# A change to a kernel

A Trainium2 kernel in raw Bass. Each change is traced through the code before it is run; then its result is given, and at the end why.

## The inputs

From the reference program:

~~~python
D_MODEL = 1024
BATCH = 1
SEQ = 256
DEPTH = 2
CTX_LEN = 256
GRID_W = 64
N_BRANCH = 3
BRANCH_W = D_MODEL // 2
RET_HEADS = 4
RET_DK = BRANCH_W // RET_HEADS
DIFF_HEADS = 4
DIFF_DV = BRANCH_W // DIFF_HEADS
DIFF_DQK = DIFF_DV // 2
MLP_GROUPS = 4
MLP_GW = BRANCH_W // MLP_GROUPS
CHUNK = 128
RET_CHUNK = 128
Q_BLOCK = 128
ROPE_BASE = 10000.0
EPS = 1e-6
KV_SIZES = (BRANCH_W, BRANCH_W, BRANCH_W, BRANCH_W)
REST_SIZES = (BRANCH_W,) * 7 + (N_BRANCH * D_MODEL,)
IN_SIZES = KV_SIZES + REST_SIZES
KV_COLS = 4 * BRANCH_W
IN_COLS = KV_COLS + 7 * BRANCH_W + N_BRANCH * D_MODEL
HEAD_DIM = 64
SB_HEADS = 8
FOX_HEADS = 8
DSA_HEADS = 8
DSA_KV_HEADS = 2
DSA_GROUP = DSA_HEADS // DSA_KV_HEADS
IDX_HEADS = 4
IDX_DIM = 64
BRANCH_WIDTH = SB_HEADS * HEAD_DIM
D_FF = 4 * D_MODEL
ROPE_THETA = 500000.0
ROT_DIM = HEAD_DIM // 4
TOPK_MAX = 256
NORM_EPS = 1e-6
COL_TOTAL = sum(COL_SIZES)
COL_SPLITS = tuple(sum(COL_SIZES[:i + 1]) for i in range(len(COL_SIZES) - 1))
def setup_inputs(seed=0):
    out = dict(first_inputs(seed))
    for name, value in second_inputs(seed + 1).items():
        if name != "x":
            out[name + "_2"] = value
    return out
def setup_inputs(seed=0):
    import zlib
    import numpy as np
    out = dict(_drawn_inputs(seed))
    spreads = {}
    factors = {'diff_lambda_k': 4.013, 'g_mix_2': 2.68, 'g_final_2': 2.712}
    for name, (base, spread) in spreads.items():
        noise = np.random.default_rng([zlib.crc32(name.encode()), seed]).standard_normal(out[name].shape)
        drawn = base * np.exp(spread * noise) if base else spread * noise
        out[name] = jnp.asarray(drawn.astype(out[name].dtype))
    for name, factor in factors.items():
        out[name] = (out[name] * factor).astype(out[name].dtype)
    return out
~~~

## The kernel

This version passes the check below. Parts that the changes do not touch are left out, as marked.

~~~python
import math
from contextlib import ExitStack, contextmanager
import numpy as np
import concourse.bass as bass
from concourse import mybir
F32, F32R, BF16, I32 = mybir.dt.float32, mybir.dt.float32r, mybir.dt.bfloat16, mybir.dt.int32
ACT, ALU, AX = mybir.ActivationFunctionType, mybir.AluOpType, mybir.AxisListType
P = 128
D = 1024
S = 256
TT = S // P
KT = D // P
CH = 512
SLAB_K = 2
MODZ, MODW, MODN = 8, 3, 256
SLOTS = 4
DEPTH = 2
# ... lines 18 to 56 left out
    rows, cols = (np.arange(S) // 64).astype(np.float32), (np.arange(S) % 64).astype(np.float32)
# ... lines 58 to 61 left out
        both = np.stack([np.cos(ang), np.sin(ang)], axis=1).astype(np.float32)
# ... lines 63 to 100 left out
def build(nc, g, out):
# ... lines 102 to 111 left out
    with ExitStack() as ctx:
# ... lines 113 to 115 left out
        whi = sb("whi", [P, SLOTS, SLAB_K, CH], F32R)
        wlo = sb("wlo", [P, SLOTS, SLAB_K, CH], F32R)
# ... lines 118 to 129 left out
        gfin = sb_at("gfin", [P, D], F32, zb + 24576)
# ... lines 131 to 146 left out
        uhi_last = sb_at("uhi_last", [P, 4, S], F32R, tb + 16384)
        ulo_last = sb_at("ulo_last", [P, 4, S], F32R, tb + 20480)
# ... lines 149 to 151 left out
        junk = sb_at("junk", [P, D], F32, place["o"])
# ... lines 153 to 195 left out
        gpreT = small[:, sm_at[1]:sm_at[2]].rearrange("p (l k) -> p l k", l=DEPTH)
        gpostT = small[:, sm_at[2]:sm_at[3]].rearrange("p (l k) -> p l k", l=DEPTH)
        bs = small[:, sm_at[3]:sm_at[4]].rearrange("p (l a) -> p l a", l=DEPTH)
        gT = small[:, sm_at[4]:sm_at[6]].rearrange("p (a l k) -> p a l k", a=2, l=DEPTH)
        logits = small[:, sm_at[6]:sm_at[7]]
        bfg = small[:, sm_at[7]:].rearrange("p (l n) -> p l n", l=DEPTH)
        eps = sb("eps", [P, 1])
        one = sb("one", [P, 1])
        ss = sb("ss", [P, 16])
        rms = sb("rms", [P, 16])
        rstd = sb("rstd", [P, 16])
        lgt = sb("lgt", [P, 6, DEPTH * 8])
        lg = sb("lg", [P, DEPTH, 2, H1])
        reachv = sb("reachv", [P, 4, 2, H1])
        lam = sb("lam", [P, 4])
        nlam = sb("nlam", [P, DEPTH])
# ... lines 212 to 216 left out
        dev = sb("dev", [P, TT])
        rstd_sq = sb("rstd_sq", [P, TT])
        gate2 = [sb_at(f"gate2_{n}", [P, TT, CH], F32, at) for n, at in enumerate((
# ... lines 220 to 224 left out
        fg = sb("fg", [P, 3, TT, NF])
        wis = sb("wis", [P, TT, NI])
        mx8 = sb("mx8", [P, TT, 8])
        hsum = sb("hsum", [P, 2, TT, 2])
        hrec = sb("hrec", [P, 2, TT, 2])
        assert place["at"] <= nc.sbuf_usable_end, (place["at"], nc.sbuf_usable_end)
        g_banks = ctx.enter_context(nc.psum_tensor("G", [P, 4, CH], F32))
        a_banks = ctx.enter_context(nc.psum_tensor("A", [P, 4, CH], F32))
        G = [g_banks[:, i] for i in range(4)]
# ... lines 234 to 239 stand in the diff
        OUT = [A[2], A[3]]
        STATE_BANKS = {0: [A[3], A[1]], 2: [A[2], A[3]]}
        UP = [[G[0], G[1]], [A[0], A[1]]]
        UP_PAIRS = [g_banks[:, 0:2], a_banks[:, 0:2]]
        UP_SUM = [pair[:, :, 0:S] for pair in UP_PAIRS]
        squares_hi, squares_lo = (uhi, uhi_last), (ulo, ulo_last)
        DOWN = [[A[2], A[3]], [G[2], G[3]]]
        def squares_of(j, n):
            return UP[j][n].rearrange("p (b s) -> p b s", b=2) if j < 2 else UP_SUM[n]
# ... lines 249 to 256 left out
        gate_copied, squared = sem("gate_copied"), sem("squared")
        raw_full = [sem(f"raw_full{i}") for i in range(SLOTS)]
        hi_ready, lo_ready, weights_used = sem("hi_ready"), sem("lo_ready"), sem("weights_used")
# ... lines 260 to 269 left out
        rms_ready, norm_ready, h_turned, h_high, h_split = (sem(n) for n in (
            "rms_ready", "norm_ready", "h_turned", "h_high", "h_split"))
        rstd_ready = sem("rstd_ready")
        tile_turned = sem("tile_turned")
        ss_ready, x_updated, x_closed = sem("ss_ready"), sem("x_updated"), sem("x_closed")
        var_ready, dev_ready, topk_step = sem("var_ready"), sem("dev_ready"), sem("topk_step")
# ... lines 276 to 295 left out
        last_rstd, out_scaled = sem("last_rstd"), sem("out_scaled")
        up_done, up_copied, up_summed = sem("up_done"), sem("up_copied"), sem("up_summed")
        ff_relu, ff_sq, ff_done, out_ready, out_stored = (sem(n) for n in (
# ... lines 299 to 325 left out
        def _(sp):
            w = Tally(sp)
            def slab(mat, row, col, slot, n=CH):
                sp.wait_ge(lo_ready, w(lo_ready))
                src = mat[bass.ds(row, SLAB_K * P), bass.ds(col, n)].rearrange("(k p) n -> p k n", p=P)
                sp.dma_start(raw[:, slot, :, 0:n], src).then_inc(raw_full[slot], 16)
# ... lines 332 to 338 left out
            def mod_slab():
# ... lines 340 to 347 left out
                if i < 4 * SLOTS:
                    if i >= MODZ:
                        sp.wait_ge(mod_used, w(mod_used))
                    sp.dma_start(modz[:, i % MODZ], src).then_inc(modz_full[i % MODZ], 16)
                else:
                    if i >= 4 * SLOTS + MODW:
                        sp.wait_ge(modw_used, w(modw_used))
                    sp.dma_start(modw[:, i % MODW], src).then_inc(modw_full[i % MODW], 16)
            sp.dma_start(cT[:].rearrange("p k a -> p (k a)"), g["p_cond"]).then_inc(cond_in, 16)
# ... lines 357 to 363 left out
            def merge(wb, wo, row_b, row_o):
# ... lines 365 to 367 left out
                for s0 in (0, 2):
                    for n in range(D // CH):
                        for s in range(2):
                            slab(wo, row_o + (s0 + s) * SLAB_K * P, n * CH, 2 * n + s)
            for n, (is_x, l, full) in enumerate(PASSES):
                if full:
                    if n == 0:
                        first_chunks()
                    for c, col in enumerate([RK, RQ, DKc, DQ, RV, DV] + LATE):
                        if n == 0 and c < 3:
                            continue
                        for s in range(SLOTS):
                            slab(flat["w_in"], l * D + s * SLAB_K * P, col, s)
# ... lines 381 to 389 left out
            for l in range(DEPTH):
# ... lines 391 to 396 left out
                merge(flat["w_branch_2"], flat["w_out_2"], l * 3 * W, l * D)
                def down(row):
                    for n in range(D // CH):
                        for s in range(2):
                            slab(flat["w_down_2"], row + s * SLAB_K * P, n * CH, 2 * n + s)
                chunk(flat["w_up_2"], l * D, 0)
                with w.loop(FF // CH - 1, {lo_ready.name: 2 * SLOTS}) as i:
                    chunk(flat["w_up_2"], l * D, i * CH + CH)
                    down(l * FF + i * CH)
# ... lines 406 to 418 stand in the diff
            pool.memset(wlo[:].bitcast(F32), 0.0).then_inc(lo_ready, SLOTS)
            def low_chunk(n):
                for s in range(SLOTS):
                    pool.wait_ge(hi_ready, w(hi_ready))
                    pool.tensor_tensor(wlo[:, s, :, 0:n], raw[:, s, :, 0:n], whi[:, s, :, 0:n].bitcast(F32), ALU.subtract)\
                        .then_inc(lo_ready, 1)
            def low_chunks(count):
                with w.loop(count, {hi_ready.name: SLOTS}) as i:
                    low_chunk(CH)
            low_chunks((slabs - DEPTH * LAYER_SLABS) // SLOTS + 1)
            for l in range(DEPTH):
                low_chunk(NARROW)
                low_chunk(NARROW)
                low_chunks(LAYER_SLABS // SLOTS - 2 - (1 if l == DEPTH - 1 else 0))
        @block.scalar
        def _(act):
# ... lines 435 to 438 left out
            def split(slot, n=CH):
                act.wait_ge(raw_full[slot], w(raw_full[slot], 16))
                act.activation(whi[:, slot, :, 0:n], raw[:, slot, :, 0:n], ACT.Copy).then_inc(hi_ready, 1)
            def split_chunk_but_last(n=CH, beside=None):
                for s in range(SLOTS - 1):
                    act.wait_ge(weights_used, w(weights_used))
                    split(s, n)
                    if beside is not None:
                        beside(s)
            def evacuate(p, dst, func, scale=None, n=CH, beside=None):
                split_chunk_but_last(n, beside)
                for t in range(TT):
                    act.wait_ge(projected, w(projected))
                    act.activation(dst[t], G[2 * p + t][:, 0:dst[t].shape[-1]], func, scale=1.0 if scale is None else scale[t])\
                       .then_inc(evacuated, 1)
                split(SLOTS - 1, n)
                if beside is not None:
# ... lines 456 to 460 left out
            def late_slab(n, dst, banks, scale=None, func=ACT.Copy):
                c, s = divmod(n, SLOTS)
                if s < SLOTS - 1:
                    act.wait_ge(weights_used, w(weights_used))
                else:
                    for t in range(TT):
                        act.wait_ge(late_projected, w(late_projected))
                        act.activation(dst[c][t], banks[t][:], func, scale=1.0 if scale is None else scale[t])\
                           .then_inc(late_evacuated, 1)
                split(s)
            def pair_counts(n_chunks):
                d = {weights_used.name: 3 * n_chunks, projected.name: TT * n_chunks}
# ... lines 473 to 475 left out
            def norm(src):
                for t in range(TT):
                    ins = act.activation(junk[:], src[:, t], ACT.Square, accum_out=ss[:, t:t + 1])
                    link(ins)
                act.activation(rms[:, 0:TT], ss[:, 0:TT], ACT.Sqrt, bias=eps[:], scale=1.0 / D).then_inc(rms_ready, 1)
            def turned_high(scale, shift, banks=HB, quarters=range(4), high=h_pairs[0]):
                for q in quarters:
                    act.wait_ge(h_turned, w(h_turned))
                    for k in range(2 * q, 2 * q + 2):
                        part = banks[q][:, (k % 2) * S:(k % 2 + 1) * S]
                        if shift is None:
                            ins = act.activation(high[q][:, k % 2], part, ACT.Copy, scale=scale(k))
                        else:
                            ins = act.activation(high[q][:, k % 2], part, ACT.Identity, scale=scale(k), bias=shift(k))
# ... lines 490 to 492 left out
                turned_high(lambda k: modT[:, 1, k, a:a + 1], lambda k: modT[:, 0, k, a:a + 1], HB_FIRST if n == 0 else HB_EDGE,
                            quarters, (h_ctx_pairs if n == 2 else h_pairs)[0])
            def copy_turned(dsts, scales):
                for n, (dst, scale) in enumerate(zip(dsts, scales)):
                    act.wait_ge(turned, w(turned))
                    act.activation(dst, A[n % 4][:, 0:dst.shape[-1]], ACT.Copy, scale=scale).then_inc(turned_copied, 1)
            def split_high(dsts, bank=0):
                for n, dst in enumerate(dsts, bank):
                    act.wait_ge(split_turned, w(split_turned))
# ... lines 502 to 507 stand in the diff
                act.wait_ge(squared, w(squared))
                if n == 0:
                    act.activation(dev[:, t:t + 1], part, ACT.Identity, scale=1.0 / D, bias=eps[:]).then_inc(dev_ready, 1)
                else:
                    act.wait_ge(dev_ready, w(dev_ready))
                    act.activation(rms[:, t:t + 1], part, ACT.Sqrt, scale=1.0 / D, bias=dev[:, t:t + 1]).then_inc(rms_ready, 1)
            def branch(u):
                act.wait_ge(weights_used, w(weights_used))
                split(2 * (u % 2))
                act.wait_ge(branch_out, w(branch_out, TT))
                split(2 * (u % 2) + 1)
            def close_by_column(ready, edge):
                for n in range(D // CH):
                    act.wait_ge(weights_used, w(weights_used))
                    split(2 * n)
                    if n == 1:
                        edge()
                    act.wait_ge(ready, w(ready, TT))
                    split(2 * n + 1)
            def merge(more, in_first, final=False, beside=None, first=0, edge=None):
                for u in range(first, 6):
# ... lines 529 to 531 left out
                    if beside is not None:
                        beside(u)
                for s in range(SLOTS):
                    if s == 2:
                        split_high(two_kt(hhi)[2:4], 2)
                    act.wait_ge(weights_used, w(weights_used))
                    split(s)
                if final:
# ... lines 540 to 542 left out
                    act.activation(rms[:, 15:16], eps[:], ACT.Sqrt)
                if final:
                    for t in range(TT):
                        for n in range(D // CH):
                            if t == TT - 1:
                                act.wait_ge(weights_used, w(weights_used))
# ... lines 549 to 558 left out
                for n in range(D // CH):
                    act.wait_ge(weights_used, w(weights_used))
# ... lines 561 to 581 left out
            def first_chunks():
# ... lines 583 to 589 left out
                for slot in range(2):
                    act.wait_ge(weights_used, w(weights_used))
                    split(slot)
                for slot in range(2, 4):
                    act.wait_ge(weights_used, w(weights_used))
# ... lines 595 to 600 left out
                for q in range(2):
                    stream_high(0, (2 + q,))
                    act.wait_ge(weights_used, w(weights_used))
                    split(q)
                for c, col in enumerate((RK, RQ, DKc)):
                    act.wait_ge(weights_used, w(weights_used))
# ... lines 607 to 611 left out
            for n, (is_x, l, full) in enumerate(PASSES):
                if n == 0:
# ... lines 614 to 616 left out
                    act.activation(lgt[:, 2], lgt[:, 1], ACT.Exp, scale=-1.0).then_inc(lg_exp, 1)
# ... lines 618 to 622 left out
                def decays(heads, l):
                    for h in heads:
# ... lines 625 to 627 left out
                        act.activation(e[:, h % 2, 1], dists[l][1], ACT.Exp, scale=lg[:, l, 1, h:h + 1]).then_inc(decay_exp, 1)
# ... lines 629 to 634 left out
                def reach(l):
                    for a in range(4):
                        for d in range(2):
                            ins = act.activation(reachv[:, a, d], lg[:, l, d], ACT.Exp,
                                                 scale=cst["reach"][:, 2 * a + d:2 * a + d + 1])
# ... lines 640 to 642 left out
                def copy_heads(g):
                    act.wait_ge(turned, w(turned))
                    dst, scale = heads_dst[g]
                    act.activation(dst.rearrange("p h s -> p (h s)"), A[g % 2][:], ACT.Copy, scale=scale).then_inc(turned_copied, 1)
# ... lines 647 to 674 left out
                def copy_states():
                    for b, bank in enumerate(STATE_BANKS[n]):
                        act.wait_ge(state_sum, w(state_sum))
                        act.activation(state[:, 2 * b:2 * b + 2].rearrange("p h d n -> p (h d n)"), bank[:], ACT.Copy,
                                       scale=DK1 ** -0.5).then_inc(state_copied, 1)
# ... lines 680 to 715 left out
                for h in range(H1):
                    for i in range(TT):
                        act.wait_ge(diff_max, w(diff_max))
                        for b in range(2):
                            ins = act.activation(e[:, i, b, 0:nk], A[2 * i + b][:, 0:nk], ACT.Exp,
                                                 bias=nmx[:, i, b:b + 1], accum_out=sums[:, i, b:b + 1])
                        ins.then_inc(diff_exp, 1)
                    if h == 1:
                        act.wait_ge(var_ready, w(var_ready))
                        act.activation(dev[:], bag[:, :, 1], ACT.Sqrt, bias=eps[:]).then_inc(dev_ready, 1)
# ... lines 726 to 733 left out
                    for t in range(TT):
                        act.wait_ge(diff_out, w(diff_out))
                        act.activation(o[:, 2, t, h * P:(h + 1) * P], G[t][:, 0:P], ACT.Copy).then_inc(diff_read, 1)
                        act.activation(rtmp[:, 2 + t, h * P:(h + 1) * P], G[t][:, 0:P], ACT.Square,
                                       accum_out=ss[:, 8 + t * H1 + h:9 + t * H1 + h]).then_inc(diff_read, 1)
# ... lines 739 to 745 left out
                act.activation(rms[:], ss[:], ACT.Sqrt, bias=eps[:], scale=1.0 / P).then_inc(rms_ready, 1)
# ... lines 747 to 795 left out
            def layer(l):
# ... lines 797 to 799 left out
                if l == 0:
                    for q in range(4):
                        act.wait_ge(h_turned, w(h_turned))
                        for k in range(2 * q, 2 * q + 2):
                            ins = act.activation(hhi[:, k, P:S], HB[q][:, k % 2 * P:(k % 2 + 1) * P], ACT.Copy,
                                                 scale=gT[:, 0, bass.ds(l, 1), k])
# ... lines 806 to 810 left out
                scale = [rstd[:, t:t + 1] for t in range(TT)]
# ... lines 812 to 814 left out
                def copy_beside(c, s):
                    for n in BESIDE.get((c, s), ()):
                        dst = t2[:, 2 * n:min(2 * n + 2, 25)].rearrange("p b s -> p (b s)")
                        act.wait_ge(turned, w(turned))
                        act.activation(dst, A[turns["n"] % 4][:, 0:dst.shape[-1]], ACT.Copy,
                                       scale=DH ** -0.5 if n // 2 in (0, 2, 4) else 1.0).then_inc(turned_copied, 1)
# ... lines 821 to 829 left out
                act.activation(fg[:, 1], fg[:, 1], ACT.Exp, scale=-1.0).then_inc(forget_exp, 1)
                act.wait_ge(forget_exp, w(forget_exp))
                act.activation(fg[:, 1], fg[:, 1], ACT.Ln, bias=one[:]).then_inc(forget_log, 1)
# ... lines 833 to 837 left out
                def softmax(i):
                    bank = PAIR[i % 2]
                    act.wait_ge(sm_max, w(sm_max))
                    for b in range(2):
                        for t, cols in enumerate((slice(0, P), slice(P, 3 * P))):
                            ins = act.activation(bank[:, b, cols], bank[:, b, cols], ACT.Exp,
                                                 bias=nmx[:, 2 * (i % 2) + t, b:b + 1], accum_out=hsum[:, i % 2, t, b:b + 1])
# ... lines 845 to 850 left out
                for i in range(PAIRS + 2):
                    if i < PAIRS:
# ... lines 853 to 856 left out
                        act.activation(own[:, 1], own[:, 0], ACT.Ln, bias=one[:]).then_inc(sb_log, 1)
# ... lines 858 to 894 left out
                if l == DEPTH - 1:
                    act.dma_start(gfin[:], g["g_final_2"].partition_broadcast(P)).then_inc(final_in, 16)
# ... lines 897 to 901 left out
                def relu_sum():
                    for n, pair in enumerate(UP_SUM):
# ... lines 904 to 909 left out
                def step(j):
                    for s in range(SLOTS - 1):
                        act.wait_ge(weights_used, w(weights_used))
# ... lines 913 to 918 left out
                    else:
                        for n, pair in enumerate(UP_PAIRS):
# ... lines 921 to 924 left out
                    for s in range(SLOTS):
                        act.wait_ge(weights_used, w(weights_used))
# ... lines 927 to 931 left out
                split(SLOTS - 1)
                step(0)
                per = {weights_used.name: 14, up_done.name: 4, up_summed.name: 4, ff_sq.name: 4}
                per |= {raw_full[s].name: 64 for s in range(SLOTS)}
                with w.loop(FF // CH // 2 - 1, per) as i:
                    step(1)
                    step(2)
                if l < DEPTH - 1:
                    close_by_column(ff_done, lambda: gained_high(0, l + 1, (0, 1)))
# ... lines 941 to 954 stand in the diff
        def _(dve):
            w = Tally(dve)
            def link(ins):
                ins.then_inc(dve_step, 1)
                dve.wait_ge(dve_step, w(dve_step))
            def norm(src):
                dve.wait_ge(rms_ready, w(rms_ready))
                link(dve.reciprocal(rstd[:, 0:TT], rms[:, 0:TT]))
                for t in range(TT):
                    dve.tensor_scalar(normed[:, t], src[:, t], rstd[:, t:t + 1], None, ALU.mult).then_inc(norm_ready, 1)
# ... lines 965 to 968 left out
            def turned_low(scale, shift, banks=HB, quarters=range(4), pairs=h_pairs):
                for q in quarters:
                    high, low = pairs[0][q], pairs[1][q]
                    dve.wait_ge(h_high, w(h_high))
                    parts = [(k, banks[q][:, (k % 2) * S:(k % 2 + 1) * S]) for k in range(2 * q, 2 * q + 2)]
                    if shift is not None:
                        for k, part in parts:
                            ins = dve.tensor_scalar(part, part, scale(k), shift(k), ALU.mult, ALU.add)
                        link(ins)
                        both = banks[q].rearrange("p (k s) -> p k s", k=2)
                        ins = dve.tensor_tensor(low, both, high.bitcast(F32), ALU.subtract)
                    else:
                        for k, part in parts:
                            ins = dve.scalar_tensor_tensor(low[:, k % 2], part, scale(k), high[:, k % 2].bitcast(F32),
                                                           ALU.mult, ALU.subtract)
                    ins.then_inc(h_split, 1)
            def token_scale():
                dve.wait_ge(rms_ready, w(rms_ready))
                dve.reciprocal(rstd[:, 0:TT], rms[:, 0:TT]).then_inc(rstd_ready, 1)
# ... lines 988 to 990 left out
            def mod_slab():
# ... lines 992 to 994 left out
                slot = (4 * SLOTS + i) % MODW
                dve.wait_ge(modw_full[slot], w(modw_full[slot], 16))
# ... lines 997 to 1021 left out
            def first_shift_scale(half):
                ks = slice(half * KT // 2, (half + 1) * KT // 2)
                rows = A[2][:, MODN:MODN + 4 * KT].rearrange("p (c k a) -> p c k a", c=2, a=2)[:, :, ks]
                bias = bmodT[:, 0, 0:2 * KT].rearrange("p (c k) -> p c k", c=2)[:, :, ks].unsqueeze(3).to_broadcast([P, 2, KT // 2, 2])
                dve.wait_ge(mod_turned, w(mod_turned))
                link(dve.tensor_tensor(modT[:, :, ks], rows, bias, ALU.add))
                dve.scalar_tensor_tensor(modT[:, 1, ks], modT[:, 1, ks], 1.0, gpreT[:, 0, ks].unsqueeze(2).to_broadcast([P, KT // 2, 2]),
                                         ALU.add, ALU.mult).then_inc(modT_ready, 1)
# ... lines 1030 to 1054 left out
            def last_residual(src):
                for t in range(TT):
                    for c in range(D // CH):
# ... lines 1058 to 1061 left out
                        dve.wait_ge(squared, w(squared))
                        ins = dve.tensor_tensor(G[2 * c + t][:], G[2 * c + t][:], gate_row[:, c * CH:(c + 1) * CH], ALU.mult)
                    link(ins)
                    dve.wait_ge(rms_ready, w(rms_ready))
# ... lines 1066 to 1074 left out
            def residual(src):
# ... lines 1076 to 1081 left out
                dve.wait_ge(rms_ready, w(rms_ready))
# ... lines 1083 to 1089 left out
            def split_low(dst_hi, dst_lo, banks=A):
                for n, (hi, lo) in enumerate(zip(dst_hi, dst_lo)):
                    dve.wait_ge(split_hi, w(split_hi))
                    dve.tensor_tensor(lo, banks[n % len(banks)][:], hi.bitcast(F32), ALU.subtract).then_inc(split_lo, 1)
# ... lines 1094 to 1103 left out
            def merge(gate, part, then_norm=None, direct=(), split=True, edge=None):
# ... lines 1105 to 1107 left out
                for u in range(6):
# ... lines 1109 to 1113 left out
                    for t in range(TT):
# ... lines 1115 to 1118 left out
                        else:
                            link(dve.tensor_tensor(bank[:], bank[:], gate(2 * b + n, t), ALU.mult))
                            dve.tensor_tensor(part(t, n), part(t, n), bank[:], ALU.add).then_inc(merged, 1)
# ... lines 1122 to 1128 left out
            dve.memset(eps[:], EPS).then_inc(eps_set, 1)
# ... lines 1130 to 1146 left out
            def other_constants():
# ... lines 1148 to 1151 left out
                dve.tensor_reduce(lam[:], dq, AX.X, ALU.add).then_inc(lam_dot, 1)
# ... lines 1153 to 1158 left out
            def angles():
# ... lines 1160 to 1167 left out
                turn = [6.28125, 0.00193500518798828125, 2 * math.pi - 6.28125 - 0.00193500518798828125]
# ... lines 1169 to 1174 left out
                dve.tensor_scalar(ang[:, 3], ang[:, 3], -1.0, math.pi / 2, ALU.mult, ALU.add).then_inc(ang_ready, 1)
# ... lines 1176 to 1181 left out
            for n, (is_x, l, full) in enumerate(PASSES):
# ... lines 1183 to 1243 left out
                if is_x:
                    for c, (col, heads, table) in enumerate(((RK, H1, rope_r), (RQ, H1, rope_r), (DKc, 2 * H1, rope_d),
                                                             (DQ, 2 * H1, rope_d))):
                        v = z[:, :, col:col + W].rearrange("p t (h c n) -> p t h c n", h=heads, c=2)
                        for t in range(TT):
# ... lines 1249 to 1257 left out
                            dve.tensor_tensor(v[:, t, :, 1], x2, s1, ALU.add).then_inc(rope_done, 1)
# ... lines 1259 to 1283 left out
                for i in range(H1 + 1):
# ... lines 1285 to 1294 left out
                    if i >= 1:
# ... lines 1296 to 1312 left out
                        if is_x:
                            part = e[:, h % 2, 1, 0:TT * P].rearrange("p (t n) -> p t n", t=TT)
                            dve.tensor_tensor(res, inner, part, ALU.add).then_inc(ret_read, 1)
# ... lines 1316 to 1325 left out
                def mix(i):
# ... lines 1327 to 1330 left out
                    dve.scalar_tensor_tensor(e[:, i % 2, 0, 0:nk], e[:, i % 2, 1, 0:nk], rsum[:, i % 2, 1:2], e[:, i % 2, 0, 0:nk],
                                             ALU.mult, ALU.add).then_inc(diff_mixed, 1)
                for h in range(H1):
# ... lines 1334 to 1348 left out
                    if h == 2:
                        dve.wait_ge(dev_ready, w(dev_ready))
# ... lines 1351 to 1356 left out
                dve.wait_ge(rms_ready, w(rms_ready))
                link(dve.reciprocal(rstd[:], rms[:]))
                link(dve.tensor_scalar(rstd[:, 8:16], rstd[:, 8:16], 1.0 - (0.8 - 0.6 * math.exp(-0.3 * l)), None, ALU.mult))
                for b, at in ((0, 0), (2, 8)):
                    ob = o[:, b].rearrange("p t (h n) -> p (t h) n", h=H1)
                    dve.tensor_tensor(ob, ob, rstd[:, at:at + 8].unsqueeze(2).to_broadcast([P, 8, P]), ALU.mult).then_inc(dve_step, 1)
# ... lines 1363 to 1392 left out
            def layer(l):
# ... lines 1394 to 1436 left out
                dve.tensor_tensor(work[:, 0:P], work[:, 0:P], causal16, ALU.add).then_inc(idx_summed, 1)
                link(dve.tensor_tensor(work[:, 2 * P:], work[:, 2 * P:], causal16, ALU.add))
                def topk_round():
                    dve.sem_inc(topk_step, 1)
# ... lines 1441 to 1443 left out
                    dve.sem_inc(topk_step, 1)
# ... lines 1445 to 1520 left out
                for c in range(D // CH):
                    for t in range(TT):
                        dve.wait_ge(out_projected, w(out_projected))
                        cols = slice(c * CH, (c + 1) * CH)
                        ins = dve.tensor_tensor(x[:, t, cols], x[:, t, cols], G[2 * c + t][:], ALU.add)
# ... lines 1526 to 1529 left out
                link(dve.tensor_tensor(rstd_sq[:], rstd[:, 0:TT], rstd[:, 0:TT], ALU.mult))
                def up_sums():
                    for n, total in enumerate(UP_SUM):
                        dve.wait_ge(up_copied, w(up_copied))
                        dve.tensor_tensor(total, total, frelu[:, n].rearrange("p (b s) -> p b s", b=2), ALU.add).then_inc(up_summed, 1)
# ... lines 1535 to 1549 left out
                        up_sums()
                        square(j)
                        squared_low(j)
                if l < DEPTH - 1:
                    for n in range(D // CH):
                        for t in range(TT):
                            ins = ff_residual(n, t)
                        ins.then_inc(x_updated, 1)
                        if n == 0:
                            gained_low(0, l + 1, (0, 1))
# ... lines 1560 to 1567 stand in the diff
                            dve.tensor_tensor(frelu[:, t], x[:, t, 0:CH], gfin[:, 0:CH], ALU.mult)
                    final(t)
            def ff_residual(n, t):
                dve.wait_ge(ff_done, w(ff_done))
                cols = slice(n * CH, (n + 1) * CH)
                return dve.scalar_tensor_tensor(x[:, t, cols], DOWN[n][t][:], rstd_sq[:, t:t + 1], x[:, t, cols],
                                                ALU.mult, ALU.add)
            def final(t):
# ... lines 1576 to 1583 stand in the diff
        def _(pe):
            w = Tally(pe)
            def product(bank, hi, lo, slot, kk, n, first, last):
                pe.matmul(bank, hi, whi[:, slot, kk, 0:n], start=first, stop=False)
                pe.matmul(bank, hi, wlo[:, slot, kk, 0:n], start=False, stop=False)
                return pe.matmul(bank, lo, whi[:, slot, kk, 0:n], start=False, stop=last)
            def slab(banks, hi, lo, s, n=CH, tiles=TT, ready=projected, fresh=False, slot=None, free=None):
                pe.wait_ge(lo_ready, w(lo_ready))
                if fresh:
                    pe.wait_ge(h_split, w(h_split))
                for t in range(tiles):
                    if free is not None:
                        pe.wait_ge(free, w(free))
                    for kk in range(SLAB_K):
                        k = s * SLAB_K + kk
                        cols = slice(t * P, (t + 1) * P)
                        ins = product(banks[t][:, 0:n], hi[s][:, kk, cols], lo[s][:, kk, cols], s if slot is None else slot, kk, n,
                                      k == 0, k == KT - 1)
                    if s == SLOTS - 1:
                        ins.then_inc(ready, 1)
                if s < SLOTS - 1:
                    ins.then_inc(weights_used, 1)
            def chunk(banks, hi, lo, n=CH, free=None, tiles=TT, ready=projected, fresh=False):
                for s in range(SLOTS):
                    if s == 0 and free is not None:
                        pe.wait_ge(free, w(free, tiles))
                    slab(banks, hi, lo, s, n, tiles, ready, fresh)
            def late_slab(n, banks):
                c, s = divmod(n, SLOTS)
                slab(banks, *h_pairs, s, ready=late_projected, free=late_evacuated if s == 0 and c > 0 else None)
            def turn_heads(blocks):
                count = (len(blocks) + 1) // 2
                for n in range(count):
                    if n >= 4:
                        pe.wait_ge(turned_copied, w(turned_copied))
                    for b, blk in enumerate(blocks[2 * n:2 * n + 2]):
# ... lines 1620 to 1655 left out
            def chunk_by_tile():
                def part(t, s):
                    for kk in range(SLAB_K):
                        k = s * SLAB_K + kk
                        cols = slice(t * P, (t + 1) * P)
# ... lines 1661 to 1670 left out
                for s in range(SLOTS - 1):
                    pe.wait_ge(h_split, w(h_split, 2 if s == 0 else 1))
                    part(1, s).then_inc(weights_used, 1)
# ... lines 1674 to 1680 left out
            def close_by_column(banks, hi, lo, k0, ready, split_waits=False):
                for n in range(D // CH):
                    for s in range(2):
                        pe.wait_ge(lo_ready, w(lo_ready))
                        if split_waits and n == 0:
                            pe.wait_ge(split_lo, w(split_lo))
                        for t in range(TT):
                            for kk in range(SLAB_K):
                                k = k0 + s * SLAB_K + kk
                                cols = slice(t * P, (t + 1) * P)
                                ins = product(banks[n][t][:], hi[:, k, cols], lo[:, k, cols], 2 * n + s, kk, CH,
                                              False, s == 1 and kk == SLAB_K - 1)
                            if s == 1:
                                ins.then_inc(ready, 1)
                        if s == 0:
# ... lines 1696 to 1704 stand in the diff
                                if split_waits and n == 0:
                                    pe.wait_ge(split_lo, w(split_lo))
                            for kk in range(SLAB_K):
                                k = k0 + s * SLAB_K + kk
                                cols = slice(t * P, (t + 1) * P)
                                ins = product(banks[n][t][:], hi[:, k, cols], lo[:, k, cols], 2 * n + s, kk, CH,
                                              False, s == 1 and kk == SLAB_K - 1)
                            if s == 1:
                                ins.then_inc(ready, 1)
                            elif t == TT - 1:
                                ins.then_inc(weights_used, 1)
                                if n == 1 and turn is not None:
                                    turn()
# ... lines 1718 to 1723 left out
            def mod_slab(bank):
# ... lines 1725 to 1728 left out
                for h in range(2):
                    for kk in range(SLAB_K):
                        at = 32 * (2 * h + kk)
                        ins = pe.matmul(bank[at:at + 32, 0:MODN], cond[:, 8 + 32 * (q * SLAB_K + kk) - 2 * c:][:, 0:32],
                                        modz[:, i % MODZ, kk, h * MODN:(h + 1) * MODN], start=i % (2 * SLOTS) == 0,
                                        stop=i % (2 * SLOTS) == 2 * SLOTS - 1, skip_group_check=True)
                ins.then_inc(mod_used, 1)
            def mod_turn(bank, src):
                turned_rows = bank[:, MODN:MODN + 4 * KT].rearrange("p (c j a) -> p j c a", j=2, a=2)
                for j in range(2):
                    ins = pe.matmul(turned_rows[:, j], src[:, j * P:(j + 1) * P], pick[:], start=True, stop=True, skip_group_check=True)
                ins.then_inc(mod_turned, 1)
            def first_chunks():
                def part(n, c, s, fresh=False):
# ... lines 1743 to 1745 left out
                    banks = (G[0:2], G[2:4], A[0:2])[c]
# ... lines 1747 to 1753 left out
                    if s < SLOTS - 1:
                        ins.then_inc(weights_used, 1)
# ... lines 1756 to 1788 left out
            def branch(u):
                b = u % 3
                for s in range(2):
                    slot = 2 * (u % 2) + s
# ... lines 1793 to 1803 left out
                    if s == 0:
                        ins.then_inc(weights_used, 1)
# ... lines 1806 to 1841 left out
            for n, (is_x, l, full) in enumerate(PASSES):
# ... lines 1843 to 1850 left out
                if n < 3:
                    pe.sem_inc(evacuated, 2 * TT)
# ... lines 1853 to 1909 left out
                elif is_x:
                    for c in range(4):
                        banks = G[2 * (c % 2):2 * (c % 2) + 2]
# ... lines 1913 to 2031 left out
            def layer(l):
                pe.sem_inc(evacuated, 2 * TT)
# ... lines 2034 to 2085 left out
                pe.matmul(OUT[1][:, P:S], part[:, 1], upto[:, 0:P], start=False, stop=True, skip_group_check=True).then_inc(cum_out, 1)
                def head_scores(i):
                    grp, p = divmod(i, PAIRS)
                    banks = [PAIR[i % 2][:, b] for b in range(2)]
# ... lines 2090 to 2108 left out
                def head_values(j):
# ... lines 2110 to 2112 left out
                    for s in range(TT):
                        for b in range(2):
# ... lines 2115 to 2118 left out
                            else:
                                ins = pe.matmul(out[rows(b), P:S], v, weights[:, b, S:3 * P], start=False, stop=True,
                                                skip_group_check=True)
                    if p % 2 == 1:
                        ins.then_inc(heads_out, 1)
                def running_sum(j):
                    bank, parts = PAIR[j % 2], tmpr[:, j % 2]
                    pe.wait_ge(sb_soft, w(sb_soft))
                    for b in range(2):
                        for n in (1, 0):
                            pe.matmul(bank[:, b, 0:3 * P], sumw[:, 0], parts[:, n, b], start=False, stop=False,
                                      skip_group_check=True)
                            ins = pe.matmul(bank[:, b, P:S], sumw[:, 1], parts[:, n, b, S:3 * P], start=False, stop=n == 0,
                                            skip_group_check=True)
# ... lines 2133 to 2183 left out
                def up(j, slabs, fresh=False):
                    for s in slabs:
# ... lines 2186 to 2188 left out
                        for f in range(CH // P):
                            part = UP[j][f // 2][:, (f % 2) * S:(f % 2 + 1) * S]
                            cols = slice(f * P, (f + 1) * P)
                            for kk in range(SLAB_K):
                                k = s * SLAB_K + kk
                                high, low = whi[:, s, kk, cols], wlo[:, s, kk, cols]
                                last = k == KT - 1 and f % 2 == 1
# ... lines 2196 to 2200 left out
                        if s < SLOTS - 1:
                            ins.then_inc(weights_used, 1)
                def up_both():
                    for s in range(SLOTS):
# ... lines 2205 to 2207 left out
                        for f in range(CH // P):
                            bank = UP_PAIRS[f // 2][:, f % 2]
                            cols = slice(f * P, (f + 1) * P)
                            for kk in range(SLAB_K):
                                k = s * SLAB_K + kk
                                pe.matmul(bank, whi[:, s, kk, cols], hparts[:, :, k], start=k == 0, stop=False, skip_group_check=True)
                                ins = pe.matmul(bank[:, 0:S], wlo[:, s, kk, cols], hhi[:, k], start=False, stop=k == KT - 1,
                                                skip_group_check=True)
                            if s == SLOTS - 1 and f % 2 == 1:
                                ins.then_inc(up_done, 1)
                        if s < SLOTS - 1:
                            ins.then_inc(weights_used, 1)
                def down(j, n):
                    for s in range(2):
# ... lines 2222 to 2224 left out
                        for t in range(TT):
                            for kk in range(SLAB_K):
                                k = s * SLAB_K + kk
                                cols = slice(t * P, (t + 1) * P)
                                ins = product(DOWN[n][t][:], squares_hi[j % 2][:, k, cols], squares_lo[j % 2][:, k, cols],
                                              2 * n + s, kk, CH, j == 0 and k == 0, False)
                        ins.then_inc(weights_used, 1)
# ... lines 2232 to 2234 left out
                    else:
                        up_both()
                    down(j, 0)
                    down(j, 1)
                up(0, (0,), True)
                turn_columns(1)
                up(0, (1, 2, 3), True)
                step(0)
                per = {lo_ready.name: 4 * SLOTS, split_lo.name: 4}
# ... lines 2244 to 2250 stand in the diff
        "diff_lambda_q", "diff_lambda_k", "w_branch_out", "w_out", "positions_2", "g_mix_2", "w_in_2", "b_forget_2",
        "w_branch_2", "w_out_2", "g_mlp_2", "w_up_2", "w_down_2", "g_final_2"]
_LARGE = ["x", "ctx", "w_mod", "w_in", "mlp_w_s", "w_branch_out", "w_out", "w_in_2", "w_branch_2", "w_out_2",
          "w_up_2", "w_down_2", "g_final_2"]
def kernel(**inputs):
    import concourse.bacc as bacc
    from concourse.bass_utils import run_bass_kernel_spmd
    nc = bacc.Bacc("TRN2", target_bir_lowering=False, num_devices=1, dynamic_dma_scratch_size=1024)
    parts, dist, head, half = constants()
# ... lines 2260 to 2268 left out
~~~

## The check

Each version is built for the chip and then run in the instruction-level simulator with its race detector on. The run must end, and the outputs must be finite and agree with the reference within bounds. A version can fail by a data race, a semaphore race, a deadlock, NaN or inf, wrong values, a read of memory that it has not written, or a refusal by the build. The simulator fills memory that was never written with NaN and refuses most reads of bytes that still belong to an earlier tile.

## Change 1, to the kernel above

~~~diff
--- before.py
+++ after.py
@@ -234,6 +234,8 @@
         A = [a_banks[:, i] for i in range(4)]
         HB = [A[2], A[3], G[2], G[3]]
         HB_EDGE = [A[2], A[3], A[2], A[3]]
+        LAST_COLS = [slice(CH, CH + 384), slice(CH + 384, D)]
+        LAST_OUT = [slice(CH, CH + 256), slice(CH + 256, D)]
         HB_FIRST = [A[0], A[1], A[3], A[2]]
         HB_OUT = [A[0], A[1], A[2], A[3]]
         PAIR = [a_banks[:, 0:2], g_banks[:, 2:4]]
@@ -406,13 +408,15 @@
                 down(l * FF + FF - CH)
             for t in range(TT):
                 for c in range(D // CH):
-                    cols = slice(c * CH, (c + 1) * CH)
+                    if c == 0 and t == TT - 1:
+                        continue
                     if c == 0:
                         sp.wait_ge(out_scaled, w(out_scaled))
-                    else:
-                        sp.wait_ge(out_ready, w(out_ready))
-                    sp.dma_start(out[0][t * P:(t + 1) * P, cols], x[:, t, cols]).then_inc(out_stored, 16)
-            sp.wait_ge(out_stored, w(out_stored, 16 * TT * (D // CH)))
+                    for cols in LAST_OUT if c == 1 and t == TT - 1 else [slice(c * CH, (c + 1) * CH)]:
+                        if c == 1:
+                            sp.wait_ge(out_ready, w(out_ready))
+                        sp.dma_start(out[0][t * P:(t + 1) * P, cols], x[:, t, cols]).then_inc(out_stored, 16)
+            sp.wait_ge(out_stored, w(out_stored, 16 * (TT * (D // CH) + 1)))
         @block.gpsimd
         def _(pool):
             w = Tally(pool)
@@ -502,6 +506,20 @@
                     act.activation(dst, A[n % 4][:], ACT.Copy).then_inc(split_hi, 1)
             def two_kt(buf, n=KT):
                 return [buf[:, 2 * q:2 * q + 2, :].rearrange("p k s -> p (k s)") for q in range(n // 2)]
+            def last_square_sums():
+                for n, cols in enumerate([slice(0, CH)] + LAST_COLS):
+                    act.wait_ge(ff_done, w(ff_done))
+                    act.wait_ge(x_closed, w(x_closed))
+                    part = ss[:, 4 + n:5 + n]
+                    act.activation(junk[:, cols], x[:, TT - 1, cols], ACT.Square, accum_out=part).then_inc(squared, 1)
+                    act.wait_ge(squared, w(squared))
+                    if n > 0:
+                        act.wait_ge(dev_ready, w(dev_ready))
+                    if n < 2:
+                        act.activation(dev[:, 1 - n:2 - n], part, ACT.Identity, scale=1.0 / D,
+                                       bias=eps[:] if n == 0 else dev[:, 1:2]).then_inc(dev_ready, 1)
+                    else:
+                        act.activation(rms[:, 1:2], part, ACT.Sqrt, scale=1.0 / D, bias=dev[:, 0:1]).then_inc(rms_ready, 1)
             def square_sum(src, t, n):
                 part = ss[:, 2 * n + t:2 * n + t + 1]
                 act.activation(junk[:, n * CH:(n + 1) * CH], src, ACT.Square, accum_out=part).then_inc(squared, 1)
@@ -941,14 +959,17 @@
                     act.wait_ge(x_updated, w(x_updated, 2))
                     return
                 for t in range(TT):
-                    for n in range(D // CH):
-                        if t == TT - 1:
-                            act.wait_ge(weights_used, w(weights_used))
+                    for n in range(D // CH if t < TT - 1 else 0):
                         act.wait_ge(ff_done, w(ff_done))
                         act.wait_ge(x_closed, w(x_closed))
                         square_sum(x[:, t, n * CH:(n + 1) * CH], t, n)
+                    if t == TT - 1:
+                        act.wait_ge(weights_used, w(weights_used, 2))
+                        last_square_sums()
                     act.wait_ge(last_rstd, w(last_rstd))
                     act.activation(x[:, t, 0:CH], frelu[:, t], ACT.Copy, scale=rstd[:, t:t + 1]).then_inc(out_scaled, 1)
+                act.wait_ge(out_scaled, w(out_scaled, TT))
+                act.dma_start(out[0][(TT - 1) * P:TT * P, 0:CH], x[:, TT - 1, 0:CH]).then_inc(out_stored, 16)
             for l in range(DEPTH):
                 layer(l)
         @block.vector
@@ -1560,8 +1581,15 @@
                     return
                 for t in range(TT):
                     for n in range(D // CH):
-                        ff_residual(n, t).then_inc(x_closed, 1)
-                        dve.wait_ge(x_closed, w(x_closed))
+                        if n == 1 and t == TT - 1:
+                            for cols in LAST_COLS:
+                                dve.wait_ge(ff_done, w(ff_done))
+                                dve.scalar_tensor_tensor(x[:, t, cols], DOWN[1][t][:, cols.start - CH:cols.stop - CH], rstd_sq[:, t:t + 1],
+                                                         x[:, t, cols], ALU.mult, ALU.add).then_inc(x_closed, 1)
+                            dve.wait_ge(x_closed, w(x_closed, 2))
+                        else:
+                            ff_residual(n, t).then_inc(x_closed, 1)
+                            dve.wait_ge(x_closed, w(x_closed))
                         if n == 0:
                             if t == 0:
                                 dve.wait_ge(final_in, w(final_in, 16))
@@ -1576,8 +1604,9 @@
                 dve.wait_ge(rms_ready, w(rms_ready))
                 dve.reciprocal(rstd[:, t:t + 1], rms[:, t:t + 1]).then_inc(last_rstd, 1)
                 dve.wait_ge(last_rstd, w(last_rstd))
-                dve.scalar_tensor_tensor(x[:, t, CH:], x[:, t, CH:], rstd[:, t:t + 1], gfin[:, CH:], ALU.mult, ALU.mult)\
-                   .then_inc(out_ready, 1)
+                for cols in LAST_OUT if t == TT - 1 else [slice(CH, D)]:
+                    dve.scalar_tensor_tensor(x[:, t, cols], x[:, t, cols], rstd[:, t:t + 1], gfin[:, cols], ALU.mult, ALU.mult)\
+                       .then_inc(out_ready, 1)
             for l in range(DEPTH):
                 layer(l)
         @block.tensor
@@ -1696,9 +1725,27 @@
                             ins.then_inc(weights_used, 1)
                             if n == 1:
                                 turn_columns(0)
-            def close_by_token(banks, hi, lo, k0, ready, split_waits=False, turn=None):
+            def close_by_token(banks, hi, lo, k0, ready, split_waits=False, turn=None, last=None):
                 for t in range(TT):
                     for n in range(D // CH):
+                        if last is not None and t == TT - 1 and n == 1:
+                            for piece in last:
+                                for s in range(2):
+                                    for kk in range(SLAB_K):
+                                        k, slot = k0 + s * SLAB_K + kk, 2 * n + s
+                                        high, low = (part[:, k, t * P:(t + 1) * P] for part in (hi, lo))
+                                        bank = banks[n][t][:, piece]
+                                        if s + kk > 0:
+                                            pe.matmul(bank, high, whi[:, slot, kk, piece], start=False, stop=True, skip_group_check=True)
+                                        elif piece is last[0]:
+                                            pe.matmul(banks[n][t][:], high, whi[:, slot, kk], start=False, stop=True)
+                                        pe.matmul(bank, high, wlo[:, slot, kk, piece], start=False, stop=True, skip_group_check=True)
+                                        ins = pe.matmul(bank, low, whi[:, slot, kk, piece], start=False, stop=True, skip_group_check=True)
+                                if piece is last[0]:
+                                    ins.then_inc(ready, 1)
+                            ins.then_inc(ready, 1)
+                            pe.sem_inc(weights_used, 1)
+                            continue
                         for s in range(2):
                             if t == 0:
                                 pe.wait_ge(lo_ready, w(lo_ready))
@@ -2244,7 +2291,10 @@
                 with w.loop(FF // CH // 2 - 1, per) as i:
                     step(1)
                     step(2)
-                (close_by_column if l < DEPTH - 1 else close_by_token)(DOWN, uhi_last, ulo_last, 0, ff_done, True)
+                if l < DEPTH - 1:
+                    close_by_column(DOWN, uhi_last, ulo_last, 0, ff_done, True)
+                else:
+                    close_by_token(DOWN, uhi_last, ulo_last, 0, ff_done, True, last=[slice(c.start - CH, c.stop - CH) for c in LAST_COLS])
             for l in range(DEPTH):
                 layer(l)
 _INS = ["x", "c", "ctx", "c_ctx", "w_mod", "b_mod", "g_pre", "g_post", "w_in", "ret_decay_logit", "mlp_w_s", "mlp_b_s",
~~~

### Trace

1. Hunks in order.
 - Constants: `LAST_COLS` = 512:896 and 896:1024; `LAST_OUT` = 512:768 and 768:1024.
 - SP tail: the store of x[:,1,0:512] is dropped, the store of x[:,1,512:] is split in two, and the final wait on `out_stored` becomes 16*5.
 - Scalar: new `last_square_sums` uses `junk`, `ss` columns 4 to 6, `dev`, `rms[:,1]`, `ff_done`, `x_closed`, `squared`, `dev_ready`.
 - Scalar tail: `weights_used` is waited by 2, and a DMA of x[:,1,0:512] is issued.
 - Vector: the last residual is split in two over `DOWN[1][1]`, and the last scaling is split by `LAST_OUT`.
 - Tensor: `close_by_token` gets `last`, with piecewise products into one bank, two `ff_done` increments and a `pe.sem_inc(weights_used, 1)`. The call site passes pieces 0:384 and 384:512.

2. Stores. SP at t=0 waits `out_scaled` 1 and stores columns 0:512, then waits `out_ready` 1 and stores 512:1024. At t=1, c=0 is skipped; c=1 waits `out_ready` 2 and 3 for 512:768 and 768:1024. That is four DMAs. The scalar queue adds one, so 5*16 = 80. Do two queues on one semaphore make a partial wait ambiguous? The only printed wait on `out_stored` is the full total, 16*(2*2+1) = 80, so no subset can meet it. The scalar DMA follows `act.wait_ge(out_scaled, w(out_scaled, TT))`, so the copy of x has completed. This closes.

3. Counts of `ff_done`. Tensor gives 1+1 for t=0, 1 for t=1 n=0, and 2 for the pieces: 5. Vector takes three through `ff_residual` and two in the piece loop: 5. Scalar takes two for t=0 and three in `last_square_sums`: 5. `x_closed` also has 3+2 increments against scalar's 2+3 waits, and vector waits 1, 1, 1, then 2. Balanced.

4. `weights_used`. The old t=1 path incremented once for each n. Now n=0 increments on a matmul and n=1 through `pe.sem_inc`. That is a sequencer step and may fire before the earlier matmul completes. Could it satisfy an older scalar wait? Before reaching it, the tensor queue has passed `lo_ready` for all four closing slabs at t=0. Those depend on scalar splits that follow the older waits. The one remaining wait asks for both increments, `w(weights_used, 2)`. No ambiguity and no cycle, because the tensor pieces wait on nothing from scalar's tail.

5. Statistics. n=0 writes `ss[:,4]` and sets `dev[:,1]` = ss/D + eps. n=1 waits `dev_ready` and sets `dev[:,0]` = ss/D + `dev[:,1]`. n=2 waits the second `dev_ready` and takes the square root with bias `dev[:,0]`. Widths 512+384+128 = 1024. Is the old `dev[:,0]` still being read? Its t=0 reader produced `rms_ready`, from which `last_rstd` came, and scalar waited `last_rstd` before t=1. Each `part` is read after a wait on `squared`. `rms[:,1:2]` is what `final(1)` reads. This closes.

6. Arithmetic of the pieces. Slots are 2 and 3, k is 0 to 3, high and low are [P,128]. For piece 0:384, s=kk=0 first multiplies high by the full 512 columns of `whi`, then adds the `wlo` and low terms on 0:384. The other three k add all three terms. For piece 384:512, s=kk=0 omits high*whi, already added by `pe.matmul(banks[n][t][:], high, whi[:, slot, kk]`, and adds the remaining terms. Every product occurs once for every column. All have start=False, so the earlier sum in the bank is kept. The sum is correct.

7. Are partial reads legal as an accumulation group? The full-width matmul has stop=True, and the later ones use `skip_group_check=True`. The Trainium skill's PSUM page allows a synchronised read of a partial sum, and start=False clears no bits. For the bytes 0:384, the increment sits on the last matmul of piece one and matmuls complete in order. The value read is final.

8. What else touches that bank during the read? `DOWN[1][1]` is `G[3]`, one 2 KiB bank. Tensor executes `if piece is last[0]: ins.then_inc(ready, 1)` and continues at once with piece two: eleven matmuls (2 for the first k, 3 for each of the other three) writing G[3][:,384:512] on all 128 partitions. Vector waits the fourth `ff_done` and reads `DOWN[1][t][:, cols.start - CH:cols.stop - CH]`, which is G[3][:,0:384] on all partitions. Is there a wait between the two? Tensor has no wait inside `for piece in last`, and vector's next `ff_done` wait comes only after the 384-column read has been issued. Nothing orders that read against the piece-two writes.

9. Do disjoint columns save it? The bytes do not overlap. The PSUM page of the Trainium skill states that a TensorE write and a VectorE read on one bank and quadrant at once raise a collision even at disjoint columns, and that the guard must be by bank and quadrant. Here all four quadrants are shared. The previous code gave `ff_done` only after the bank's last matmul, so its read of G[3] followed every write.

10. Could timing keep them apart? The eleven writes of 128 columns are issued without a pause behind the signal, and the vector read runs 384 columns, so overlap is expected if vector is already waiting. Vector has only the t=1 n=0 residual and the `frelu` product before it. The other residual reads use G[2], A[2] and A[3], whose matmuls had finished before their increments.

11. Remaining places. The two x pieces written by vector are disjoint and scalar reads each after its own `x_closed`. The last scalings follow `rms_ready`, after all squares. `gfin[:, cols]` matches x in width. Operands are SBUF or PSUM on engines that reach them, and offset 384 in fp32 is aligned. No further fault appears.

12. Weighing. Counts, sums and stores hold. The one fault is the unordered pair on bank G[3]: tensor writing columns 384:512 while vector reads 0:384. It is a PSUM bank conflict by the stated hardware rule. A detector that compares only bytes would let it through, which keeps a pass quite possible. The forecast is a failure as a data race through that bank.

Verdict before the run: it fails with a data race (chance of passing: 46 in 100).

### Result

The version failed with a data race.

~~~text
PsumBankConflict: PSUM bank conflict (core 0): DVE READ(G) and the earlier PE WRITE(G) both use PSUM bank 3, partitions 0-31, and nothing orders them: the earlier instruction is PE instruction #8643 and engine DVE is only synchronized with PE instructions through #8632.
Prior Instruction I-15556 :  PE Matmult out=[dt.float32@G_set+1920:[[2048, 128], [1, 128]]] in=[dt.float32r@whi_50_set+3968:[[4096, 128], [1, 128]], dt.float32r@ulo_last_77_set+896:[[1024, 128], [1, 128]]] start_tensor_calc=False stop_tensor_calc=True tile_size=(128, 128) tile_position=(0, 0)  update:S[ff_done]++1
Current Instruction I-6666 : DVE TensorScalarPtr wait:S[ff_done]>=8 out=[dt.float32@x_52_set+1536:[[2048, 128], [1, 384]]] in=[dt.float32@G_set+1536:[[2048, 128], [1, 384]], dt.float32@rstd_sq_129_set+1:[[2, 128], [1, 1]], dt.float32@x_52_set+1536:[[2048, 128], [1, 384]]] op0=AluOpType.mult reverse0=False op1=AluOpType.add reverse1=False apply_transpose=False is_tensor_scalar_addr=False is_scalar_tensor_tensor=True is_tensor_tensor_scan=False negate_second_output=False  update:S[x_closed]++1
~~~

## Trying a fix

Step 8 found this fault. PE #8643 is the last piece-two matmul, at byte 1920 of bank 3; the DVE residual waits `ff_done` 8 and reads 384 columns from byte 1536. PE must wait for that read before piece two.

~~~diff
--- before.py
+++ after.py
@@ -274,4 +274,5 @@
         rstd_ready = sem("rstd_ready")
         tile_turned = sem("tile_turned")
+        piece_read = sem("piece_read")
         ss_ready, x_updated, x_closed = sem("ss_ready"), sem("x_updated"), sem("x_closed")
         var_ready, dev_ready, topk_step = sem("var_ready"), sem("dev_ready"), sem("topk_step")
@@ -1587,5 +1588,6 @@
                                 dve.scalar_tensor_tensor(x[:, t, cols], DOWN[1][t][:, cols.start - CH:cols.stop - CH], rstd_sq[:, t:t + 1],
                                                          x[:, t, cols], ALU.mult, ALU.add).then_inc(x_closed, 1)
-                            dve.wait_ge(x_closed, w(x_closed, 2))
+                                dve.wait_ge(x_closed, w(x_closed))
+                                dve.sem_inc(piece_read, 1)
                         else:
                             ff_residual(n, t).then_inc(x_closed, 1)
@@ -1744,4 +1746,5 @@
                                 if piece is last[0]:
                                     ins.then_inc(ready, 1)
+                                    pe.wait_ge(piece_read, w(piece_read))
                             ins.then_inc(ready, 1)
                             pe.sem_inc(weights_used, 1)
~~~

Vector raises `piece_read` only after its residual's own `x_closed` increment, so piece two follows the 384-column read. The vector tally still advances by two. Vector's second increment follows the second `ff_done`, hence the tensor wait. No cycle appears: vector's first piece needs nothing from piece two. The price is lost overlap on that bank and one semaphore; a fault hidden behind the first remains the main risk. Chance of passing: 88 in 100.

The patched version passed the check.

The pass confirms that bank 3 is now ordered; it was not run on a chip. The offsets 1920 and 1536 in the message count fp32 elements of G, whose partition step is 2048: they are columns 384 and 0 of bank 3, not bytes. The patch cures the conflict. It gives up the overlap of piece two with vector's 384-column residual. Scalar's last square sums are held too, because `pe.sem_inc(weights_used, 1)` stands behind the new wait. The other pieces and split stores stay. Vector's second `piece_read` increment has no waiter and could go.

## Why change 1 failed

PSUM accesses by two engines must be ordered by bank and quadrant, not by address; the rule is on the Trainium skill's PSUM page, and the check applies it. Before the change, `ready` was raised at `s == 1`, on the last product into the bank. A chip would be harmed when the two overlap: that page reports `PSUM_COLLISION` and wrong read data even for disjoint columns. The overlap itself is not run on a chip.

The trace in hindsight. The forecast was right. Step 8 decided it, and step 9 supplied the rule. The result settles the doubt in step 12 about a detector that compares only bytes.

Step 10 is false in "Vector has only the t=1 n=0 residual and the `frelu` product before it". `final(0)` also stands before it, with its waits on `rms_ready` and `last_rstd` and the scaling of x. The overlap called expected is therefore only possible; the missing order does not depend on it.

Step 7's "the bytes 0:384" should be columns 0:384, which are 1536 bytes.

Step 4 rested partly on scalar lines that are left out; the pass of the patched version shows no fault there.

To carry over. When a result in one PSUM bank is signalled in column pieces, check whether the tensor engine still writes that bank after the early increment. Disjoint columns do not order a vector or scalar access against those writes; a later piece on the same quadrants needs another bank or a wait.
